# A change to a kernel

A Trainium2 kernel in raw Bass. Each change is traced through the code before it is run; then its result is given, and at the end why.

## The inputs

From the reference program:

~~~python
D_MODEL = 1024
BATCH = 1
SEQ = 512
DEPTH = 2
MIX_WIDTH = D_MODEL
DIFF_HEADS = 4
DIFF_D = D_MODEL // 16
DIFF_DV = 2 * DIFF_D
GLA_HEADS = 4
GLA_DV = D_MODEL // 8
GLA_DK = GLA_DV // 2
GLA_GATE_RANK = 16
GLA_GATE_NORMALIZER = 16.0
GLA_CHUNK = 64
PEER_HEADS = 8
PEER_N_KEYS = 128
PEER_N_EXPERTS = PEER_N_KEYS * PEER_N_KEYS
PEER_D_KEY = 256
PEER_TOPK = 16
PEER_TOKEN_BLOCK = 128
ATTN_Q_BLOCK = 128
RMS_EPS = 1e-6
IN_SIZES = (
    DIFF_HEADS * 2 * DIFF_D,
    DIFF_HEADS * 2 * DIFF_D,
    DIFF_HEADS * DIFF_DV,
    GLA_HEADS * GLA_DK,
    GLA_HEADS * GLA_DK,
    GLA_HEADS * GLA_DV,
    GLA_HEADS * GLA_DV,
    GLA_GATE_RANK,
)
IN_COLS = sum(IN_SIZES)
kernel_name = "hymba_diffattn_gla_peer"
_drawn_inputs = setup_inputs
def setup_inputs(seed: int = 0) -> dict:
    key = jax.random.key(seed)
    ks = jax.random.split(key, 20)
    def nrm(k, shape, scale):
        return jax.random.normal(k, shape, jnp.float32) * scale
    return {
        "x": nrm(ks[0], (BATCH, SEQ, D_MODEL), 1.0),
        "attn_norm_w": 1.0 + nrm(ks[1], (DEPTH, D_MODEL), 0.02),
        "w_in": nrm(ks[2], (DEPTH, D_MODEL, IN_COLS), D_MODEL ** -0.5),
        "diff_q_norm_w": 1.0 + nrm(ks[3], (DEPTH, DIFF_D), 0.02),
        "diff_k_norm_w": 1.0 + nrm(ks[4], (DEPTH, DIFF_D), 0.02),
        "lambda_q1": nrm(ks[5], (DEPTH, DIFF_D), 0.1),
        "lambda_k1": nrm(ks[6], (DEPTH, DIFF_D), 0.1),
        "lambda_q2": nrm(ks[7], (DEPTH, DIFF_D), 0.1),
        "lambda_k2": nrm(ks[8], (DEPTH, DIFF_D), 0.1),
        "diff_out_norm_w": 1.0 + nrm(ks[9], (DEPTH, DIFF_DV), 0.02),
        "gla_gate_w2": nrm(ks[10], (DEPTH, GLA_GATE_RANK, GLA_HEADS * GLA_DK), GLA_GATE_RANK ** -0.5),
        "gla_gate_b": nrm(ks[11], (DEPTH, GLA_HEADS * GLA_DK), 0.01),
        "gla_out_norm_w": 1.0 + nrm(ks[12], (DEPTH, GLA_DV), 0.02),
        "w_out": nrm(ks[13], (DEPTH, MIX_WIDTH, D_MODEL), MIX_WIDTH ** -0.5),
        "ffn_norm_w": 1.0 + nrm(ks[14], (DEPTH, D_MODEL), 0.02),
        "peer_w_q": nrm(ks[15], (DEPTH, D_MODEL, PEER_HEADS * PEER_D_KEY), D_MODEL ** -0.5),
        "peer_sub_keys": nrm(ks[16], (DEPTH, PEER_HEADS, 2, PEER_N_KEYS, PEER_D_KEY // 2),
                             (PEER_D_KEY // 2) ** -0.5),
        "peer_u": nrm(ks[17], (DEPTH, PEER_N_EXPERTS, D_MODEL), D_MODEL ** -0.5),
        "peer_v": nrm(ks[18], (DEPTH, PEER_N_EXPERTS, D_MODEL), PEER_HEADS ** -0.5),
    }
def setup_inputs(seed=0):
    import zlib
    import numpy as np
    out = dict(_drawn_inputs(seed))
    spreads = {}
    factors = {'gla_gate_b': 4.12}
    for name, (base, spread) in spreads.items():
        noise = np.random.default_rng([zlib.crc32(name.encode()), seed]).standard_normal(out[name].shape)
        drawn = base * np.exp(spread * noise) if base else spread * noise
        out[name] = __import__('jax').numpy.asarray(drawn.astype(out[name].dtype))
    for name, factor in factors.items():
        out[name] = (out[name] * factor).astype(out[name].dtype)
    return out
~~~

## The kernel

This version passes the check below. Parts that the changes do not touch are left out, as marked.

~~~python
import math
from contextlib import ExitStack
import concourse.bass as bass
from concourse import mybir
F32 = mybir.dt.float32
U32 = mybir.dt.uint32
ALU = mybir.AluOpType
ACT = mybir.ActivationFunctionType
AX_X = mybir.AxisListType.X
P = 128
EPS = 1e-6
GLA_CHUNK = 64
GATE_NORMALIZER = 16.0
TOPK = 16
HALF = 2
W_COLS = 512
U_RING = 6
V_RING = 6
W_RING = 2
DIAGS = 4
ACT_BANKS = 3
DVE_BANKS = 3
V_EVERY = 8
LEAD = 10
LOWEST = -3.0e38
MASKED = -1.0e30
class Count:
    def __init__(self):
        self.n = {}
    def next(self, name):
        self.n[name] = self.n.get(name, 0) + 1
        return self.n[name]
def trunk(nc, x, attn_norm_w, w_in, q_norm_w, k_norm_w, lq1, lk1, lq2, lk2, diff_norm_w, gate_w2, gate_b,
          gla_norm_w, w_out, ffn_norm_w, w_q, keys_t, peer_u, peer_v, out):
    _, SEQ, D = x.shape
    LAYERS = w_in.shape[0]
    RANK, GK = gate_w2.shape[1:]
    HD = diff_norm_w.shape[1]
    DD = q_norm_w.shape[1]
    QH = D // 2
    HEADS = QH // HD
    GD = GK // HEADS
    PAIRS = HEADS // 2
    KC = D // P
    TILES = SEQ // P
    HALVES = TILES // HALF
    FRONTS = LAYERS * HALVES
    GROUPS = keys_t.shape[2]
    KEYS = keys_t.shape[3]
    PH = GROUPS // 2
    EXPERTS = peer_u.shape[1]
    PROJ_ORDER = (0, 1, 3, 2, 5, 4)
    PROJ = len(PROJ_ORDER)
    GPC = W_COLS // P
    CHUNKS = LAYERS * TILES * PH
    SLOTS = TOPK
    HPC = GPC // 2
    V_DVE = SLOTS // V_EVERY
    V_PE = SLOTS - V_DVE
    HTOK = HALF * P
    SMALL_LOADS = 16 * LAYERS * 11
    u_rows = peer_u.rearrange("l e d -> (l e) d")
    v_rows = peer_v.rearrange("l e d -> (l e) d")
    LAM_INIT = [0.8 - 0.6 * math.exp(-0.3 * l) for l in range(LAYERS)]
    NORM_PARTS = 5
    QK_AT = 2 * 2 * HALF - 1
    QK_FLIP_AT = QK_AT + 8
    LR_AT = QK_AT + 4
    ATTN_AT = QK_FLIP_AT + HALF + 1
    ATTN_STEP = 5
    ATTN_STEPS = HALF * HEADS // 2
    GLA_AT = (LR_AT + 2, LR_AT + 16)
    FINISH_AT = (ATTN_AT + 14, ATTN_AT + 24)
    MIX_AT = (ATTN_AT + 23, FINISH_AT[1] + 5)
    OUT_AT = tuple(p + 2 for p in MIX_AT)
    OUT_STEPS = 2 * D // W_COLS
    STATS_AT = tuple(p + OUT_STEPS for p in OUT_AT)
    MID_STEPS = STATS_AT[1] + 4
    PROJ_STEPS = 2 * PROJ * HALF
    ROUTE_TILE = 5
    ROUTE_STEP = HALF * ROUTE_TILE
    ROUTE_LEAD = 7
    QJ = GROUPS // GPC
    QS = GPC // 2 + HALF
    ROUTE_PARTS = QJ * ROUTE_STEP
    QUERY_AT = STATS_AT[1]
    SIL_AT = (7, 11)
    def product_at(p):
        if p < PROJ_STEPS:
            return ("in", *divmod(p // 2, HALF)) if p % 2 == 0 else None
        for i in range(HALF):
            if p in range(OUT_AT[i], OUT_AT[i] + OUT_STEPS, 2):
                return "out", (p - OUT_AT[i]) // 2, i
        return ("query", 0, 0) if p == QUERY_AT else None
    PRODUCT_PARTS = [2 * (product_at(p) is not None) for p in range(MID_STEPS)]
    PARTS = NORM_PARTS + MID_STEPS + sum(PRODUCT_PARTS) + ROUTE_PARTS
    PARTS_ALONE = PARTS - ROUTE_PARTS + ROUTE_TILE
    tiles = range(HALF)
    groups = [(2 * g, 0, "proj") for g in range(PROJ * HALF)] + [(LR_AT, 1, "lr")]
    groups += [(QK_FLIP_AT + i, 2, "qkT") for i in tiles for _ in range(2)]
    groups += [(ATTN_AT + ATTN_STEP * (s + 1), 3, "aT") for s in range(ATTN_STEPS) for _ in range(2)]
    groups += [(GLA_AT[i] + p, 4 + i, "gla") for i in tiles for p in (4, 4, 7)]
    groups += [(MIX_AT[i], 6, "mixT") for i in tiles for _ in range(2)]
    groups += [(STATS_AT[i] + 2, 7, "h2T") for i in tiles for _ in range(2)]
    groups += [(QUERY_AT, 0, "route"), (QUERY_AT + 2, 1, "route")]
    act_order = ["hT"] * 2 * HALF + [name for _, _, name in sorted(groups)] + ["route"] * (QS * QJ - 2)
    ACT_GROUPS = len(act_order)
    groups = [(OUT_AT[i] + 2 * j, 0, "out") for i in tiles for j in range(OUT_STEPS // 2)]
    groups += [(ATTN_AT + ATTN_STEP * s + h, 3, "attn") for s in range(ATTN_STEPS) for h in (0, 0, 1, 1)]
    groups += [(ATTN_AT + ATTN_STEP * (s + 1) + 2, 3, "attn") for s in range(ATTN_STEPS)]
    groups += [(GLA_AT[i] + p, 4 + i, "gla") for i in tiles for p in (0, 9, 9, 10, 12, 12)]
    dve_order = [name for _, _, name in sorted(groups)]
    DVE_GROUPS = len(dve_order)
    ATTN_DONE = tuple(min(4 * (s + 1), 4 * ATTN_STEPS) + s for s in (HEADS // 2, HEADS))
    def up_to(order, name, n):
        return [at for at, other in enumerate(order) if other == name][n - 1] + 1
    def queried(j):
        return QS * j + GPC // 2 if j else 3
    def scored(j, i):
        return QS * j + GPC // 2 + i + 1 if j else 2 * (i + 1)
    def read(k, name, n):
        return k * DVE_GROUPS + up_to(dve_order, name, n)
    def emptied(k, name, n):
        return k * ACT_GROUPS + up_to(act_order, name, n)
    with ExitStack() as ctx:
        def sb(name, shape, dt=F32):
            return ctx.enter_context(nc.sbuf_tensor(name, shape, dt))
        def sem(name):
            return ctx.enter_context(nc.semaphore(name))
        u_ring = sb("u_ring", [P, U_RING, D])
        v_ring = sb("v_ring", [P, V_RING, D])
        w_ring = sb("w_ring", [P, W_RING, KC, W_COLS])
        xs = sb("xs", [P, TILES, D])
        h2 = sb("h2", [P, TILES, D])
        hT = sb("hT", [P, KC, HTOK])
        mix = sb("mix", [P, HALF, D])
        h1 = mix
# ... lines 138 to 142 left out
        qT = sb("qT", [P, HEADS, HTOK])
        v_nat = sb("v_nat", [P, TILES, QH])
        hT_flat = hT[:, :, :].rearrange("p c t -> p (c t)")
        aT = hT_flat.rearrange("p (h c) -> p h c", h=HEADS)
# ... lines 147 to 152 left out
        lrT = sb("lrT", [RANK + 1, HTOK])
        lam_in = h2[:, TILES - 1, 0:4 * LAYERS * DD].rearrange("p (a l d) -> p a l d", a=4, l=LAYERS)
        lam_sum = sb("lam_sum", [P, 2, LAYERS])
        neg_lam = sb("neg_lam", [P, LAYERS])
# ... lines 157 to 167 left out
        def gla_scratch(t0):
            flat = h2[:, t0:t0 + HALF, :].rearrange("p i d -> p (i d)")
            qd, ki, kdc, sil, qkiT = (flat[:, a:b] for a, b in (
                (0, GK), (GK, 2 * GK), (2 * GK, 4 * GK), (4 * GK, 4 * GK + QH), (4 * GK + QH, 2 * D)))
            return (qd, ki, kdc.rearrange("p (c k) -> p c k", c=2), sil,
                    qkiT.rearrange("p (a t) -> p a t", a=4))
# ... lines 174 to 179 left out
        ms = sb("ms", [P, 2 * 2 * HEADS * HALF])
        rs = sb("rs", [P, 2 * 2 * HEADS * HALF])
        neg_max = sb("neg_max", [P, 4])
        row_sum = sb("row_sum", [P, 4])
        row_inv = sb("row_inv", [P, 4])
        qpT = work[:, 0:2 * GPC * HTOK].rearrange("p (b g c) -> p b g c", b=2, g=GPC)
        scores = mix[:, :, :].rearrange("p i (b g k) -> p i b g k", b=2, k=KEYS)
        free = [2 * GPC * HTOK]
        def scratch(n, dt=F32):
            free[0] += n
            ap = work[:, free[0] - n:free[0]]
            return ap if dt == F32 else ap.bitcast(dt)
        PICKS = HPC * TOPK
        top_s = scratch(GPC * TOPK).rearrange("p (g k) -> p g k", k=TOPK)
        top_i = scratch(GPC * TOPK, U32).rearrange("p (g k) -> p g k", k=TOPK)
        top_f = scratch(GPC * TOPK).rearrange("p (g k) -> p g k", k=TOPK)
        cand = scratch(PICKS * TOPK).rearrange("p (h k) -> p h k", h=HPC)
        best = scratch(PICKS).rearrange("p (h k) -> p h k", h=HPC)
        expo = scratch(PICKS).rearrange("p (h k) -> p h k", h=HPC)
        pos = scratch(PICKS, U32)
        pos_ij = scratch(2 * PICKS, U32).rearrange("p (a k) -> p a k", a=2)
        pos_f = scratch(2 * PICKS).rearrange("p (a k) -> p a k", a=2)
        sel = scratch(2 * PICKS).rearrange("p (a k) -> p a k", a=2)
        pick = scratch(PICKS * TOPK)
        gsum = sb("gsum", [P, HPC])
        gates = sb("gates", [P, TILES, PH, TOPK])
        experts = sb("experts", [P, TILES, PH * TOPK], U32)
        dots = sb("dots", [P, 2, SLOTS])
        acts = sb("acts", [P, 2, SLOTS])
        wts = sb("wts", [P, 2, SLOTS])
        diag = sb("diag", [P, DIAGS, P])
        peer_acc = ctx.enter_context(nc.psum_tensor("peer_acc", [P, D], F32))
        act_bank = [ctx.enter_context(nc.psum_tensor(f"act_bank{i}", [P, 512], F32)) for i in range(ACT_BANKS)]
        dve_bank = [ctx.enter_context(nc.psum_tensor(f"dve_bank{i}", [P, 512], F32)) for i in range(DVE_BANKS)]
        x_loaded = [sem(f"x_loaded{t}") for t in range(TILES)]
        small_loaded = sem("small_loaded")
        attn_w_loaded = sem("attn_w_loaded")
        ffn_w_loaded = sem("ffn_w_loaded")
        keys_loaded = sem("keys_loaded")
        w_loaded = [sem(f"w_loaded{i}") for i in range(W_RING)]
        u_landed = [sem(f"u_landed{i}") for i in range(U_RING)]
        v_landed = [sem(f"v_landed{i}") for i in range(V_RING)]
        stored = sem("stored")
        consts_ready = sem("consts_ready")
        pool_step = sem("pool_step")
        act_step = sem("act_step")
        dve_step = sem("dve_step")
        prep_ready = sem("prep_ready")
        lam_exp = sem("lam_exp")
        act_filled = sem("act_filled")
        act_emptied = sem("act_emptied")
        dve_filled = sem("dve_filled")
        dve_emptied = sem("dve_emptied")
        sums_ready = sem("sums_ready")
        seed_ready = sem("seed_ready")
        squares_ready = sem("squares_ready")
        h1_ready = sem("h1_ready")
        h2_ready = sem("h2_ready")
        qk_ready = sem("qk_ready")
        scores_ready = sem("scores_ready")
        exp_ready = sem("exp_ready")
        a_ready = sem("a_ready")
        soft_ready = sem("soft_ready")
        g_ready = sem("g_ready")
        gla_ready = sem("gla_ready")
# ... lines 245 to 255 left out
        peer_added = sem("peer_added")
        block = ctx.enter_context(nc.Block())
        def by_vector(s):
            return s % V_EVERY == V_EVERY - 1
        def v_count(c, s):
            mine = s // V_EVERY + 1
            return c * V_DVE + mine if by_vector(s) else c * V_PE + s + 1 - s // V_EVERY
        def interleave(front, slot_u, slot_v, begin):
            parts = (None for k in range(FRONTS) for _ in front(k))
            for _ in range(PARTS_ALONE):
                next(parts)
            for s in range(SLOTS):
                slot_u(0, s)
            done = 0
            for n in range(CHUNKS * SLOTS):
                c, s = divmod(n, SLOTS)
                if c + 1 < CHUNKS:
                    slot_u(c + 1, s)
                if s == 0:
                    begin(c)
                due = min(n + 1, LEAD) + (n + 1) * PARTS // (HALF * PH * SLOTS)
                for _ in range(due - done):
                    next(parts, None)
# ... lines 279 to 281 left out
        def _(sp):
            def load_x(t0):
                for t in range(t0, t0 + HALF):
                    sp.dma_start(xs[:, t, :], x[0, t * P:(t + 1) * P, :]).then_inc(x_loaded[t], 16)
# ... lines 286 to 288 left out
            def load_w(n, source):
                if n >= W_RING:
                    sp.wait_ge(*used[n - W_RING])
                sp.dma_start(w_ring[:, n % W_RING], source).then_inc(w_loaded[n % W_RING], 16)
            n = 0
            for k in range(FRONTS):
# ... lines 295 to 302 left out
                used += [(dve_filled, read(k, "out", D // W_COLS + j + 1)) for j in range(D // W_COLS)]
                used += [(act_filled, emptied(k, "route", queried(j))) for j in range(QJ)]
                for j, source in enumerate(sources):
                    load_w(n, source)
                    n += 1
                    if k % HALVES == HALVES - 1 and l + 1 < LAYERS and j == 2:
                        sp.wait_ge(h1_ready, HALF * (k + 1))
                        sp.dma_start(norm_w[:, 0, :], attn_norm_w[l + 1].partition_broadcast(P)).then_inc(attn_w_loaded, 16)
                    if k % HALVES == 0 and l > 0 and j == 2:
                        sp.wait_ge(h2_ready, HALF * k)
                        sp.dma_start(norm_w[:, 1, :], ffn_norm_w[l].partition_broadcast(P)).then_inc(ffn_w_loaded, 16)
                        sp.wait_ge(act_filled, ACT_GROUPS * k)
                        sp.dma_start(keysT[:], keys_t[l]).then_inc(keys_loaded, 16)
                    if k == 0 and j == 1:
                        small = 0
                        for ll in range(LAYERS):
# ... lines 319 to 334 left out
                        sp.dma_start(keysT[:], keys_t[0]).then_inc(keys_loaded, 16)
                        for t0 in range(HALF, TILES, HALF):
                            load_x(t0)
            for t in range(TILES):
                sp.wait_ge(peer_added, (LAYERS - 1) * TILES + t + 1)
                sp.dma_start(out[0, t * P:(t + 1) * P, :], xs[:, t, :]).then_inc(stored, 16)
            sp.wait_ge(stored, 16 * TILES)
        @block.gpsimd
        def _(pool):
            count = Count()
            def link(ins):
                ins.then_inc(pool_step, 1)
                pool.wait_ge(pool_step, count.next("step"))
            def keep(ap, op, base, mult, pattern, fill):
                link(pool.affine_select(out=ap, in_=ap, compare_op=op, fill=fill, base=base,
                                        pattern=pattern, channel_multiplier=mult))
# ... lines 351 to 373 left out
            def gather(table, ring, depth, landed, c, s):
                n = c * SLOTS + s
                tile, head = divmod(c, PH)
                e = head * TOPK + s
                pool.indirect_dma_start(
                    ring[:, n % depth, :], None, table,
                    bass.IndirectOffsetOnAxis(ap=experts[:, tile % TILES, e:e + 1], axis=0),
                ).then_inc(landed[n % depth], 16)
            for c in range(-1, CHUNKS):
                if c + 1 < CHUNKS and (c + 1) % HPC == 0:
                    k, part = divmod(c + 1, HALF * PH)
                    i, head = divmod(part, PH)
                    pool.wait_ge(routed, (k * QJ + head // HPC) * HALF + i + 1)
                for s in range(SLOTS):
                    if c + 1 < CHUNKS:
                        n = (c + 1) * SLOTS + s
                        if n >= U_RING:
                            pool.wait_ge(u_used, n - U_RING + 1)
                        gather(u_rows, u_ring, U_RING, u_landed, c + 1, s)
                    if c >= 0:
                        n = c * SLOTS + s
                        if n >= V_RING:
                            old_c, old_s = divmod(n - V_RING, SLOTS)
                            pool.wait_ge(v_added if by_vector(old_s) else v_used, v_count(old_c, old_s))
                        gather(v_rows, v_ring, V_RING, v_landed, c, s)
        @block.scalar
        def _(act):
            count = Count()
            def link(ins):
                ins.then_inc(act_step, 1)
                act.wait_ge(act_step, count.next("step"))
            def bank():
                n = count.next("bank")
                act.wait_ge(act_filled, n)
                return act_bank[(n - 1) % ACT_BANKS]
            def empty(to, cols=512, rows=P):
                b = bank()
                nc.scalar.activation(to, b[0:rows, 0:cols], ACT.Copy).then_inc(act_emptied, 1)
            def rsqrt_seed(cols, width):
                link(nc.scalar.activation(seed_ln[:, cols], sq[:, cols], ACT.Ln, bias=eps_c[:], scale=1.0 / width))
                nc.scalar.activation(seed[:, cols], seed_ln[:, cols], ACT.Exp, scale=-0.5).then_inc(seed_ready, 1)
            def stats(t, i):
                link(nc.scalar.activation(square[:], xs[:, t, :], ACT.Square, accum_out=sq[:, i:i + 1]))
                rsqrt_seed(slice(i, i + 1), D)
            def empty_hT(i):
                for g in range(2):
                    empty(hT[:, 4 * g:4 * g + 4, i * P:(i + 1) * P])
            act.wait_ge(consts_ready, 1)
            def front(k):
                l, t0 = k // HALVES, (k % HALVES) * HALF
                for p in range(NORM_PARTS):
                    if p < HALF:
                        if l == 0:
                            act.wait_ge(x_loaded[t0 + p], 16)
                        else:
                            act.wait_ge(peer_added, (l - 1) * TILES + t0 + p + 1)
                        stats(t0 + p, p)
                    if p >= 3:
                        empty_hT(p - 3)
                    yield
                for p in range(MID_STEPS):
                    j, i = divmod(p // 2, HALF)
                    if p == 1 and k:
                        act.wait_ge(routed, k * QJ * HALF)
                    if p % 2 == 1 and j < PROJ:
                        source = PROJ_ORDER[j]
                        if source < 2:
                            empty(dqk[:, i, source * QH:(source + 1) * QH])
                        elif source == 2:
                            empty(v_nat[:, t0 + i, :])
                        else:
                            empty(gla_in[:, i, (source - 3) * W_COLS:(source - 2) * W_COLS])
                    if p == QUERY_AT + 1:
                        empty(qpT[:, 0, :, 0:P])
                    for _ in range(PRODUCT_PARTS[p]):
                        yield
                    if p == QUERY_AT + 3:
                        empty(scores[:, 0, 0])
                    if p == LR_AT + 1:
                        empty(lrT[0:RANK, :], HTOK, RANK)
                    i = p - QK_FLIP_AT - 1
                    if 0 <= i < HALF:
                        empty(qT[:, :, i * P:(i + 1) * P])
                        empty(kT[:, :, (t0 + i) * P:(t0 + i + 1) * P])
                    if p in (QK_AT + 1, QK_AT + 3):
                        i = (p - QK_AT) // 2
                        if i:
                            act.wait_ge(sums_ready, count.next("sums"))
                        act.wait_ge(act_emptied, emptied(k, "proj", 2 * HALF))
                        nc.scalar.activation(square[:], dqk[:, i, :], ACT.Square).then_inc(squares_ready, 1)
                    if p == QK_AT + 5:
                        act.wait_ge(sums_ready, count.next("sums"))
                        rsqrt_seed(slice(0, HALF * 4 * HEADS), DD)
                    if p == QK_AT + 6 and k == 0:
                        act.wait_ge(prep_ready, 1)
                        nc.scalar.activation(lam_sum[:], lam_sum[:], ACT.Exp).then_inc(lam_exp, 1)
                    attend(t0, p - ATTN_AT)
                    for i in range(HALF):
                        linear(k, t0, i, p - GLA_AT[i])
                    for i in range(HALF):
                        finish(k, i, p - FINISH_AT[i])
                        if p == MIX_AT[i] + 1:
                            empty_hT(i)
                        if p == STATS_AT[i]:
                            act.wait_ge(dve_emptied, read(k, "out", D // W_COLS * (i + 1)))
                            stats(t0 + i, i)
                        if p == STATS_AT[i] + 3:
                            empty_hT(i)
                    yield
                for p in range(ROUTE_PARTS):
                    if p == 2:
                        empty(qpT[:, 0, :, P:2 * P])
                    if p == 4:
                        empty(scores[:, 1, 0])
                    j, part = divmod(p + ROUTE_LEAD, ROUTE_STEP)
                    if 0 < j < QJ and part in (2, 4):
                        empty(qpT[:, j % 2, part - 2:part, :])
                    if 0 < j < QJ and part == 6:
                        if j >= 2:
                            act.wait_ge(routed, (k * QJ + j - 1) * HALF)
                        for i in range(HALF):
                            empty(scores[:, i, j % 2])
                    n, part = divmod(p, ROUTE_TILE)
                    if part == 3:
                        act.wait_ge(gate_arg, k * QJ * HALF + n + 1)
                        nc.scalar.activation(expo, expo, ACT.Exp).then_inc(gate_exp, 1)
                    yield
            def attend(t0, at):
                step, part = divmod(at, ATTN_STEP)
                if part == 1 and 0 < step <= ATTN_STEPS:
                    i, hg = divmod(step - 1, HEADS // 2)
                    keys = (t0 + i + 1) * P
                    for h in (2 * hg, 2 * hg + 1):
                        empty(aT[:, h, 0:keys], keys)
                if part == 3 and 0 <= step < ATTN_STEPS:
                    keys = (t0 + step // (HEADS // 2) + 1) * P
                    act.wait_ge(scores_ready, count.next("scores"))
# ... lines 511 to 537 left out
            def finish(k, i, part):
                if part == 0:
                    act.wait_ge(dve_emptied, max(read(k, "gla", 6 * (i + 1)),
                                                 read(k, "attn", ATTN_DONE[i])))
                    nc.scalar.activation(square[:], mix[:, i, :], ACT.Square).then_inc(squares_ready, 1)
                if part == 2:
                    act.wait_ge(sums_ready, count.next("sums"))
                    rsqrt_seed(slice(0, 2 * HEADS), HD)
            def begin(c):
                act.wait_ge(u_used, (c + 1) * SLOTS)
                nc.scalar.activation(acts[:, c % 2, :], dots[:, c % 2, :], ACT.Gelu).then_inc(act_ready, 1)
            def slot_v(c, s):
                if s == 0:
                    act.wait_ge(wts_ready, c + 1)
                if by_vector(s):
                    return
                n = v_count(c, s) - 1
                if n >= DIAGS:
                    act.wait_ge(v_used, n - DIAGS + 1)
                nc.scalar.activation(diag[:, n % DIAGS, :], ident[:], ACT.Copy,
                                     scale=wts[:, c % 2, s:s + 1]).then_inc(diag_ready, 1)
            interleave(front, lambda c, s: None, slot_v, begin)
        @block.vector
        def _(dve):
            count = Count()
            def link(ins):
                ins.then_inc(dve_step, 1)
                dve.wait_ge(dve_step, count.next("step"))
            def tell(ins, sem, name):
                ins.then_inc(sem, 1)
                dve.wait_ge(sem, count.next(name))
            def bank():
                n = count.next("bank")
                dve.wait_ge(dve_filled, n)
                return dve_bank[(n - 1) % DVE_BANKS]
            def release(ins):
                tell(ins, dve_emptied, "emptied")
            def rsqrt(cols, width):
                dve.wait_ge(seed_ready, count.next("seed"))
                nc.vector.tensor_scalar(ms[:, cols], sq[:, cols], 1.0 / width, EPS, ALU.mult, ALU.add)
                link(nc.vector.tensor_tensor(rs[:, cols], seed[:, cols], seed[:, cols], ALU.mult))
                link(nc.vector.tensor_tensor(rs[:, cols], rs[:, cols], ms[:, cols], ALU.mult))
                link(nc.vector.tensor_scalar(rs[:, cols], rs[:, cols], -0.5, 1.5, ALU.mult, ALU.add))
                link(nc.vector.tensor_tensor(rs[:, cols], rs[:, cols], seed[:, cols], ALU.mult))
            def norm(to, t, i, weight, ready, name):
                rsqrt(slice(i, i + 1), D)
                tell(nc.vector.scalar_tensor_tensor(out=to, in0=xs[:, t, :], scalar=rs[:, i:i + 1], in1=weight,
                                                    op0=ALU.mult, op1=ALU.mult), ready, name)
            def over(ap, n, w):
                return ap.unsqueeze(2).to_broadcast([P, n, w])
            def each(ap, n, w):
                return ap.unsqueeze(1).to_broadcast([P, n, w])
            def prepare():
                dve.wait_ge(small_loaded, SMALL_LOADS)
                for a in range(2):
                    link(nc.vector.tensor_tensor(lam_in[:, 2 * a], lam_in[:, 2 * a], lam_in[:, 2 * a + 1], ALU.mult))
                    ins = nc.vector.tensor_reduce(lam_sum[:, a, :], lam_in[:, 2 * a], op=ALU.add, axis=AX_X)
                    if a == 0:
                        link(ins)
                ins.then_inc(prep_ready, 1)
                for l in range(LAYERS):
                    link(nc.vector.tensor_scalar_mul(qk_w[:, l, 0, :], qk_w[:, l, 0, :], DD ** -0.5))
                    link(nc.vector.tensor_scalar_mul(head_w[:, l, 0, :], head_w[:, l, 0, :], 1.0 - LAM_INIT[l]))
            dve.wait_ge(consts_ready, 1)
            def first8(values, tops, index, n):
                for g in range(n):
                    ins = nc.vector.max(tops[:, g, 0:8], values[:, g, :])
                link(ins)
                for g in range(n):
                    nc.vector.max_index(index[:, g, 0:8], tops[:, g, 0:8], values[:, g, :])
                for g in range(n):
                    ins = nc.vector.match_replace(values[:, g, :], tops[:, g, 0:8], values[:, g, :], LOWEST)
                link(ins)
            def next8(values, tops, index, n):
                for g in range(n):
                    ins = nc.vector.max(tops[:, g, 8:16], values[:, g, :])
                link(ins)
                for g in range(n):
                    ins = nc.vector.max_index(index[:, g, 8:16], tops[:, g, 8:16], values[:, g, :])
                link(ins)
            def front(k):
# ... lines 619 to 621 left out
                for p in range(NORM_PARTS):
                    if 1 <= p <= HALF:
                        norm(h1[:, p - 1, :], t0 + p - 1, p - 1, norm_w[:, 0, :], h1_ready, "h1")
                    yield
                if k % HALVES == 0 and l > 0:
                    link(nc.vector.memset(state[:, 0], 0.0))
                if k == 0:
                    prepare()
                for p in range(MID_STEPS):
                    for i in range(HALF):
                        j, odd = divmod(p - OUT_AT[i] - 1, 2)
                        if 0 <= j < D // W_COLS and not odd:
                            b = bank()
                            v = xs[:, t0 + i, j * W_COLS:(j + 1) * W_COLS]
# ... lines 636 to 646 left out
                    if p in (QK_AT + 7, QK_AT + 8):
# ... lines 648 to 650 left out
                        for j in range(2):
# ... lines 652 to 655 left out
                            else:
                                tell(ins, qk_ready, "qk")
                    if p == QK_AT + 9 and k == 0:
                        dve.wait_ge(lam_exp, 1)
                        link(nc.vector.tensor_tensor(neg_lam[:], lam_sum[:, 1, :], lam_sum[:, 0, :], ALU.subtract))
                        for ll in range(LAYERS):
                            link(nc.vector.tensor_scalar_add(neg_lam[:, ll:ll + 1], neg_lam[:, ll:ll + 1],
                                                             -LAM_INIT[ll]))
                    attend(k, l, t0, p - ATTN_AT)
                    for i in range(HALF):
                        linear(k, t0, i, p - GLA_AT[i])
                    for i in range(HALF):
                        finish(l, t0, i, p - FINISH_AT[i])
                        if p == STATS_AT[i] + 1:
                            dve.wait_ge(ffn_w_loaded, 16 * (l + 1))
                            norm(h2[:, t0 + i, :], t0 + i, i, norm_w[:, 1, :], h2_ready, "h2")
                    yield
                for p in range(ROUTE_PARTS):
                    n, part = divmod(p, ROUTE_TILE)
                    j, i = divmod(n, HALF)
                    route(k, l, t0, i, j, part)
                    yield
            def attend(k, l, t0, at):
                step, part = divmod(at, ATTN_STEP)
                keys = (t0 + step // (HEADS // 2) + 1) * P
                now = 0 <= step < ATTN_STEPS
                if at == 1:
                    dve.wait_ge(act_emptied, emptied(k, "qkT", 2 * HALF))
                if part in (1, 2) and now:
                    for m in (2 * part - 2, 2 * part - 1):
                        b = bank()
                        release(nc.vector.tensor_tensor(probs[:, m, 0:keys], b[:, 0:keys],
                                                        causal[:, SEQ - keys:], ALU.add))
                    if part == 2:
                        tell(nc.vector.tensor_reduce(neg_max[:], probs[:, :, 0:keys], op=ALU.max, axis=AX_X,
                                                     negate=True), scores_ready, "scores")
                if part == 3 and 0 < step <= ATTN_STEPS:
                    i, hg = divmod(step - 1, HEADS // 2)
                    b = bank()
                    release(nc.vector.tensor_copy(mix[:, i, hg * 2 * HD:(hg + 1) * 2 * HD], b[:, 0:2 * HD]))
                if part == 4 and now:
                    dve.wait_ge(exp_ready, count.next("exp"))
                    link(nc.vector.reciprocal(row_inv[:], row_sum[:]))
# ... lines 699 to 760 left out
            def finish(l, t0, i, part):
# ... lines 762 to 770 left out
                if part == 4:
# ... lines 772 to 774 left out
                    tell(nc.vector.tensor_tensor(mix[:, i, QH:D], mix[:, i, QH:D], sil, ALU.mult), mix_ready, "mix")
            def route(k, l, t0, i, j, part):
                t, heads = t0 + i, slice(j * HPC, (j + 1) * HPC)
                square_of = [P, HPC, TOPK, TOPK]
# ... lines 779 to 782 left out
                def looked_up(c):
                    link(nc.vector.tensor_tensor(flat, over(pos_f[:, c, :], PICKS, TOPK),
                                                 each(iota[:], PICKS, TOPK), ALU.is_equal))
                    link(nc.vector.tensor_tensor(four, four, fs[:, :, c, :].unsqueeze(2).to_broadcast(square_of),
                                                 ALU.mult))
                    link(nc.vector.tensor_reduce(sel[:, c, :], flat, op=ALU.add, axis=AX_X))
                if part == 0:
                    dve.wait_ge(act_emptied, emptied(k, "route", scored(j, i)))
                    first8(scores[:, i, j % 2], top_s, top_i, GPC)
                if part == 1:
# ... lines 793 to 799 left out
                    first8(cand, best, best_pos, HPC)
                    next8(cand, best, best_pos, HPC)
                    tell(nc.vector.tensor_tensor(expo, best, over(best[:, :, 0], HPC, TOPK), ALU.subtract),
                         gate_arg, "gate_arg")
                if part == 3:
                    nc.vector.tensor_scalar(pos_ij[:, 0, :], pos, 4, None, ALU.logical_shift_right)
                    link(nc.vector.tensor_scalar(pos_ij[:, 1, :], pos, TOPK - 1, None, ALU.bitwise_and))
                    link(nc.vector.tensor_copy(pos_f, pos_ij))
                    looked_up(0)
                if part == 4:
                    looked_up(1)
                    dve.wait_ge(gate_exp, (k * QJ + j) * HALF + i + 1)
                    link(nc.vector.tensor_reduce(gsum[:], expo, op=ALU.add, axis=AX_X))
                    link(nc.vector.reciprocal(gsum[:], gsum[:]))
                    link(nc.vector.tensor_tensor(gates[:, t, heads], expo, over(gsum[:], HPC, TOPK), ALU.mult))
                    link(nc.vector.scalar_tensor_tensor(out=sel[:, 0, :], in0=sel[:, 0, :], scalar=float(KEYS),
                                                        in1=sel[:, 1, :], op0=ALU.mult, op1=ALU.add))
                    tell(nc.vector.tensor_scalar_add(experts[:, t, j * PICKS:(j + 1) * PICKS], sel[:, 0, :],
                                                     float(l * EXPERTS)), routed, "routed")
            def add_tile(tile):
                dve.wait_ge(v_used, (tile + 1) * PH * V_PE)
                v = xs[:, tile % TILES, :]
                tell(nc.vector.tensor_tensor(v, v, peer_acc[:], ALU.add), peer_added, "peer_added")
            def begin(c):
                if c % PH == 0 and c > 0:
                    add_tile(c // PH - 1)
                tile, head = divmod(c, PH)
                dve.wait_ge(act_ready, c + 1)
                tell(nc.vector.tensor_tensor(wts[:, c % 2, :], acts[:, c % 2, :], gates[:, tile % TILES, head, :],
                                             ALU.mult), wts_ready, "wts")
            def slot_u(c, s):
                tile, n = c // PH, c * SLOTS + s
                dve.wait_ge(u_landed[n % U_RING], 16 * (n // U_RING + 1))
                row = u_ring[:, n % U_RING, :]
                tell(nc.vector.scalar_tensor_tensor(
                    out=row, in0=row, scalar=1.0, in1=h2[:, tile % TILES, :],
                    op0=ALU.mult, op1=ALU.mult, accum_out=dots[:, c % 2, s:s + 1]), u_used, "u_used")
            def slot_v(c, s):
                if not by_vector(s):
                    return
                tile, n = c // PH, c * SLOTS + s
                dve.wait_ge(v_landed[n % V_RING], 16 * (n // V_RING + 1))
                v = xs[:, tile % TILES, :]
                tell(nc.vector.scalar_tensor_tensor(out=v, in0=v_ring[:, n % V_RING, :],
                                                    scalar=wts[:, c % 2, s:s + 1], in1=v,
                                                    op0=ALU.mult, op1=ALU.add), v_added, "v_added")
            interleave(front, slot_u, slot_v, begin)
            add_tile(LAYERS * TILES - 1)
        @block.tensor
        def _(pe):
            count = Count()
            weights = [0]
            def fill_act():
                n = count.next("act")
                if n > ACT_BANKS:
                    pe.wait_ge(act_emptied, n - ACT_BANKS)
                return act_bank[(n - 1) % ACT_BANKS]
            def fill_dve():
                n = count.next("dve")
                if n > DVE_BANKS:
                    pe.wait_ge(dve_emptied, n - DVE_BANKS)
                return dve_bank[(n - 1) % DVE_BANKS]
            def all_emptied():
                pe.wait_ge(act_emptied, count.n["act"])
            def flip(blocks):
                b = fill_act()
                for j, block_ in enumerate(blocks):
                    ins = nc.tensor.transpose(b[:, j * P:(j + 1) * P], block_, ident[:])
                ins.then_inc(act_filled, 1)
            def next_weights():
                n = weights[0]
                weights[0] += 1
                pe.wait_ge(w_loaded[n % W_RING], 16 * (n // W_RING + 1))
                return w_ring[:, n % W_RING]
            def flip_tile(source):
                for g in range(2):
                    flip([source[:, (4 * g + j) * P:(4 * g + j + 1) * P] for j in range(4)])
            def product(b, i, w, half):
                for c in range(half * KC // 2, (half + 1) * KC // 2):
                    ins = nc.tensor.matmul(b[:], hT[:, c, i * P:(i + 1) * P], w[:, c, :],
                                           start=(c == 0), stop=(c == KC - 1))
                return ins
            pe.wait_ge(consts_ready, 1)
            def front(k):
# ... lines 884 to 891 left out
                for p in range(MID_STEPS):
                    if product_at(p):
                        kind, j, i = product_at(p)
                        if kind == "query":
                            pe.wait_ge(act_emptied, emptied(k, "h2T", 2))
                            w = next_weights()
                            b = fill_act()
                            query(b, w, 0, 0)
                            yield
                            query(b, w, 0, 1).then_inc(act_filled, 1)
                            yield
                        else:
                            if kind == "in":
                                if i == 0:
                                    w = next_weights()
                                b, filled = fill_act(), act_filled
                            else:
                                if i == 0:
                                    w_of_out.append(next_weights())
                                w = w_of_out[j]
                                if j == 0:
                                    pe.wait_ge(act_emptied, emptied(k, "mixT", 2 * (i + 1)))
                                b, filled = fill_dve(), dve_filled
                            product(b, i, w, 0)
                            yield
                            product(b, i, w, 1).then_inc(filled, 1)
                            yield
                    if p == LR_AT:
                        pe.wait_ge(small_loaded, SMALL_LOADS)
                        b_lr = fill_act()
                        for c in range(KC):
                            ins = nc.tensor.matmul(b_lr[0:RANK, 0:HTOK], w_lr[:, l, c, :], hT[:, c, :],
                                                   start=(c == 0), stop=(c == KC - 1))
                        ins.then_inc(act_filled, 1)
                    i = p - QK_FLIP_AT
                    if 0 <= i < HALF:
                        pe.wait_ge(qk_ready, k * HALF + i + 1)
                        for j in range(2):
                            flip([dqk[:, i, j * QH + h * P:j * QH + (h + 1) * P] for h in range(HEADS)])
                    attend(k, t0, p - ATTN_AT)
                    for i in range(HALF):
                        linear(k, l, t0, i, p - GLA_AT[i])
                    for i in range(HALF):
                        if p == MIX_AT[i]:
                            pe.wait_ge(mix_ready, k * HALF + i + 1)
                            flip_tile(mix[:, i, :])
                        if p == QUERY_AT + 2 and i == 0:
                            pe.wait_ge(keys_loaded, 16 * (l + 1))
                            pe.wait_ge(act_emptied, emptied(k, "route", 1))
                            score(0, 0)
                        if p == STATS_AT[i] + 2:
                            pe.wait_ge(h2_ready, k * HALF + i + 1)
                            flip_tile(h2[:, t0 + i, :])
                    yield
                for p in range(ROUTE_PARTS):
                    if p == 0:
                        pe.wait_ge(act_emptied, emptied(k, "h2T", 2 * HALF))
                        b = fill_act()
                        query(b, w, 1, 0)
                    if p == 1:
                        query(b, w, 1, 1).then_inc(act_filled, 1)
                    if p == 3:
                        pe.wait_ge(act_emptied, emptied(k, "route", 3))
                        score(0, 1)
                    j, part = divmod(p + ROUTE_LEAD, ROUTE_STEP)
                    if 0 < j < QJ and part < GPC:
                        if part == 0:
                            w = next_weights()
                        g, s = divmod(part, 2)
                        if s == 0:
                            b = fill_act()
                        for c in range(KC):
                            ins = nc.tensor.matmul(b[:, s * HTOK:(s + 1) * HTOK], w[:, c, part * P:(part + 1) * P],
                                                   hT[:, c, :], start=(c == 0), stop=(c == KC - 1))
                        if s == 1:
                            ins.then_inc(act_filled, 1)
                    if 0 < j < QJ and part == GPC + 1:
                        pe.wait_ge(act_emptied, emptied(k, "route", queried(j)))
                        for i in range(HALF):
                            score(j, i)
                    yield
            def query(b, w, i, half):
                for g in range(half * GPC // 2, (half + 1) * GPC // 2):
                    for c in range(KC):
                        ins = nc.tensor.matmul(b[:, g * P:(g + 1) * P], w[:, c, g * P:(g + 1) * P],
                                               hT[:, c, i * P:(i + 1) * P], start=(c == 0), stop=(c == KC - 1))
                return ins
            def score(j, i):
                b = fill_act()
                for g in range(GPC):
                    ins = nc.tensor.matmul(b[:, g * P:(g + 1) * P], qpT[:, j % 2, g, i * P:(i + 1) * P],
                                           keysT[:, GPC * j + g, :], start=True, stop=True)
                ins.then_inc(act_filled, 1)
            def attend(k, t0, at):
                step, part = divmod(at, ATTN_STEP)
                last_i, last_hg = divmod(step - 1, HEADS // 2)
                last_tile = t0 + last_i
                after = 0 < step <= ATTN_STEPS
                if part == 0 and after:
                    pe.wait_ge(a_ready, k * ATTN_STEPS + step)
                    for h in range(2):
                        flip([probs[:, 2 * h, j * P:(j + 1) * P] for j in range(last_tile + 1)])
                if at == 0:
                    pe.wait_ge(act_emptied, emptied(k, "qkT", 2 * HALF))
                if part < 2 and 0 <= step < ATTN_STEPS:
                    i, hg = divmod(step, HEADS // 2)
                    keys = (t0 + i + 1) * P
                    h = 2 * hg + part
                    for m in range(2):
                        rows = slice(m * DD, (m + 1) * DD)
                        b = fill_dve()
                        nc.tensor.matmul(b[:, 0:keys], qT[rows, h, i * P:(i + 1) * P], kT[rows, h, 0:keys],
                                         start=True, stop=True).then_inc(dve_filled, 1)
                if part == 2 and after:
                    pe.wait_ge(act_emptied, emptied(k, "aT", 2 * step))
                    b = fill_dve()
# ... lines 1008 to 1014 left out
            def linear(k, l, t0, i, part):
                T = k * HALF + i
# ... lines 1017 to 1054 left out
                if part == 12:
# ... lines 1056 to 1061 left out
                    for c in range(2):
                        toks = slice(c * GLA_CHUNK, (c + 1) * GLA_CHUNK)
                        for pair in range(PAIRS):
                            ins = nc.tensor.matmul(b[toks, pair * 2 * HD:(pair + 1) * 2 * HD], qkiT[:, pair, toks],
                                                   state[:, c, pair, :], start=False,
                                                   stop=(c == 1 and pair == PAIRS - 1), skip_group_check=True)
                    ins.then_inc(dve_filled, 1)
            def slot_v(c, s):
                if by_vector(s):
                    return
                tile, head = divmod(c, PH)
                n = c * SLOTS + s
                e = head * TOPK + s
                last = head == PH - 1 and v_count(c, s) == (c + 1) * V_PE
                if e == 0 and tile > 0:
                    pe.wait_ge(peer_added, tile)
                pe.wait_ge(v_landed[n % V_RING], 16 * (n // V_RING + 1))
                pe.wait_ge(diag_ready, v_count(c, s))
                for j in range(D // 512):
                    ins = nc.tensor.matmul(peer_acc[:, j * 512:(j + 1) * 512], diag[:, (v_count(c, s) - 1) % DIAGS, :],
                                           v_ring[:, n % V_RING, j * 512:(j + 1) * 512],
                                           start=(e == 0), stop=last)
                ins.then_inc(v_used, 1)
            interleave(front, lambda c, s: None, slot_v, lambda c: None)
_NAMES = ["x", "attn_norm_w", "w_in", "diff_q_norm_w", "diff_k_norm_w", "lambda_q1", "lambda_k1", "lambda_q2",
          "lambda_k2", "diff_out_norm_w", "gla_gate_w2", "gla_gate_b", "gla_out_norm_w", "w_out", "ffn_norm_w",
          "peer_w_q", "peer_sub_keys", "peer_u", "peer_v"]
def kernel(**inputs):
# ... lines 1090 to 1095 left out
    for name in _NAMES:
# ... lines 1097 to 1102 left out
        args.append(nc.dram_tensor(f"in_{name}", a.shape, _mybir.dt.from_np(a.dtype), kind="ExternalInput").ap())
    shape = tuple(inputs["x"].shape)
    args.append(nc.dram_tensor("out_0", shape, _mybir.dt.float32, kind="ExternalOutput").ap())
# ... lines 1106 to 1109 left out
~~~

## The check

Each version is built for the chip and then run in the instruction-level simulator with its race detector on. The run must end, and the outputs must be finite and agree with the reference within bounds. A version can fail by a data race, a semaphore race, a deadlock, NaN or inf, wrong values, a read of memory that it has not written, or a refusal by the build. The simulator fills memory that was never written with NaN and refuses most reads of bytes that still belong to an earlier tile.

## Change 1, to the kernel above

~~~diff
--- before.py
+++ after.py
@@ -18,7 +18,7 @@
 V_RING = 6
 W_RING = 2
 DIAGS = 4
-ACT_BANKS = 3
+ACT_BANKS = 2
 DVE_BANKS = 3
 V_EVERY = 8
 LEAD = 10
~~~

### Trace

1. The diff has one hunk, `ACT_BANKS = 3` to `2`. It alters the number of `act_bank` PSUM tensors, the index `(n - 1) % ACT_BANKS` on scalar and tensor queues, and the wait `pe.wait_ge(act_emptied, n - ACT_BANKS)` in `fill_act`. No shape or other semaphore changes.

2. Space and indexing. `peer_acc` takes two banks, so PSUM use falls from 2+3+3=8 to 7. Group n uses bank (n-1)%2 on both engines. Group 3 reuses bank 0 only after `act_emptied` reaches 1. The increment is attached to the activation, which the Trainium skill says fires on completion. A collision or an overwrite of an unread group is closed by that wait.

3. The wait is now one group tighter. Can the tensor queue stop at a fill whose release sits later on the scalar queue, behind work that needs the tensor queue? Constants: HEADS=4, QK_FLIP_AT=15, ATTN_AT=18, GLA_AT=(13,27), QUERY_AT=53, MID_STEPS=57. There are 17 products, so PARTS=5+57+34+40=136 and PARTS_ALONE=101.

4. The first front (k=0) runs 101 parts before any slot_v, so p=15 to 20 has no slot work between its parts there. For n>=9, parts done after iteration n are 111+floor((n+1)*136/256). A front takes exactly 256 iterations.

5. Front 1, p=16. Earlier parts number 5+16+16=37, so p=16 covers parts 37, 38, 39. The two qkT groups of p=15 are followed by the proj fill in part 37. That fill now needs the first qkT emptied, and the scalar queue does this after two product yields, in part 39. Part 37 falls in n=118 and part 39 in n=122. Between them lie slots 118, 119 (vector), 120 and 121. The scalar queue makes three diags; `n - DIAGS + 1` allows four ahead. No tile begins there, so this place closes.

6. Next places: p=17 is part 40, and p=18 covers 41, 42, 43 because `product_at(18)` exists. The order is proj(16), qkT, qkT, gla, gla (p=17), proj(18). With three banks the proj(18) fill needs the last qkT emptied, done at p=17 by `i = p - QK_FLIP_AT - 1`, part 40. With two banks it needs the first gla group of p=17 emptied.

7. The scalar `linear` body is left out, so the exact line emptying that group is unseen. The printed order bounds it: it follows the qkT empties of p=17 and precedes the proj(18) empty at the start of p=19. Thus it is in `linear` at p=17 or p=18. Other printed mid-step groups are emptied one step after filling. The part-7 gla group must follow proj(20), emptied at p=21, so it is not emptied in its own step either. The likely place is p=18, where `linear` follows both `for _ in range(PRODUCT_PARTS[p])` yields: part 43.

8. Placement in iterations. Part 41: floor(127*0.53125)=67, total 178, so n=126. Part 43: floor reaches 69 at n=129. Slots 126, 127 and 128 lie between. The tail of `interleave` is left out; the loop form, with `begin(c)` before the parts, leaves slot_v after them.

9. Follow the waits. The tensor queue stops in part 41 before slot 126. The scalar queue passes slot 126, skips 127 as by_vector, and at n=128 (chunk 8, s=0) meets `act.wait_ge(wts_ready, c + 1)`, value 9. The vector queue signals that in `begin(8)` only after `add_tile(0)`, which waits `v_used` >= 1*8*14=112. Slot 126 is the 112th tensor slot (127 is vector). It is behind the stalled fill. The fill awaits part 43, part 43 is behind slot 128, and slot 128 awaits slot 126: a cycle.

10. Further places. At p=55, score, h2T, h2T: the second h2T needs the score emptied in part 95, while the fill is in part 94; no tile boundary is near. In the route steps, the j fills need groups emptied by part 6 of the preceding j or part 2 or 4 of the same one. The other tile boundary lies between parts 110 and 111, route steps 14 and 15, where query fills need the previous j's scores, already emptied. These close.

11. Weighing: no race or numeric change appears, since the change only adds ordering. The cycle at the first tile boundary rests on program order, so it would occur on every timing; its one unseen link is the gla empty at p=18 rather than p=17. The forecast is a hang during front 1.

Verdict before the run: it deadlocks (chance of passing: 9 in 100).

### Result

The version deadlocked.

~~~text
DeadlockException: Deadlock detected!
simulate(): machine quiescent with 22 timeline(s) still parked — deadlock:
  Core 0: PE waits for ACT, ACT waits for DVE, DVE waits for PE.
  Core 0: PE is stuck at I-19969 (Matmult, kernel.py:879): act_emptied (Sem130) is 77 and must be >= 78. ACT I-8988 (Activation, kernel.py:526) would add 1, but comes 5 instructions after I-8983, where ACT is stuck; 158 more instructions would add to it.
  Core 0: ACT is stuck at I-8983 (EventSemaphore, just before kernel.py:557): wts_ready (Sem152) is 8 and must be >= 9. DVE I-12843 (TensorTensor, kernel.py:828) would add 1, but comes 2 instructions after I-12840, where DVE is stuck; 55 more instructions would add to it.
  Core 0: DVE is stuck at I-12840 (TensorTensor, kernel.py:822): v_used (Sem154) is 111 and must be >= 112. PE I-19976 (Matmult, kernel.py:1081) would add 1, but comes 6 instructions after I-19969, where PE is stuck; 784 more instructions would add to it.
  Core 0: PL is stuck at I-1358 (RegisterMove, just before kernel.py:378): v_used (Se
~~~

## Trying a fix

Steps 7 to 9 found this fault: PE at I-19969 needs act_emptied 78 (it is 77), ACT needs wts_ready 9, DVE needs v_used 112 (it is 111). The pool line is cut. The repair must bring part 43 before slot 128; `LEAD` moves every queue's front together.

~~~diff
--- before.py
+++ after.py
@@ -22,5 +22,5 @@
 DVE_BANKS = 3
 V_EVERY = 8
-LEAD = 10
+LEAD = 11
 LOWEST = -3.0e38
 MASKED = -1.0e30
~~~

Parts done become 112+floor((n+1)*136/256). Part 41 moves to n=124 and part 43 to n=127, before slot 128; three diags lie between. For part 37 to part 39 it is n=116 to 120, again three. The other tile boundary follows route step 15, whose fills need earlier scores. Front 2 starts near n=301, after `peer_added` reaches 2 at n=256. The risk is a left-out wait that meets the new phase, but a one-part shift makes that unlikely. Chance of passing: 88 in 100.

The patched version passed the check.

The run confirms that no queue stalls and the outputs agree; the patched version was not run on a chip. It cures the fault for these constants and gives up no part of the change. "moves every queue's front together" is false: sync and pool do not use `interleave`. "near n=301" should be n=303. That the release sits in part 43 rests on step 7's guess at left-out lines. One part is exactly what was missing: with `LEAD = 10`, 179 parts are done before slot 128 and 180 are needed, so the patch leaves none to spare, and the count depends on `PARTS`. The try's "must bring part 43 before slot 128" is too strong: moving the fill of part 41 behind slot 126 would break this cycle too.

## Why change 1 failed

A fill in a ring of banks awaits the release `ACT_BANKS` groups back, so no queue may have to pass, before that release, a wait that needs the filler's later slots. With three banks the p=18 product awaited the last qkT group, released in part 40, ahead of that fill; the third bank was the protection. A chip would hang too: these are real semaphore waits, and the Trainium skill names unsatisfiable waits as a hang cause.

The trace in hindsight. The forecast was right. Step 9 decided it, on the iterations worked out in step 8. One detail of step 10 is false, without effect on the forecast: its rule for the route steps does not hold for j=1, whose two query fills await the groups that the scalar queue empties at route steps 2 and 4. Step 11 is false where it calls the gla empty the "one unseen link": the cycle also rests on the left-out tail of `interleave`, since slot 126 ahead of the parts of n=126 would not be behind the fill.

Step 7 inferred from surrounding order, not from a printed line, that gla is emptied at p=18, and step 8 assumed slot_v after the parts, since both bodies are left out. The failing run bears both out: the missing increment comes after the `wts_ready` wait, and slot 126 comes after the fill of n=126.

That run passed the fills of step 10 in front 0 but did not reach those of the later fronts. The run of the patched version passed them there too, though with the phase moved by one part: the other tile boundary then falls between parts 111 and 112.

To carry over. When a ring of PSUM banks shrinks, recompute for each fill which earlier group it now awaits, and check whether the engine that empties that group first passes a wait that depends on the filling engine's later work. In this kernel the boundary between tiles is one such place, and the limit of `DIAGS` outstanding diags is another.
